# A change to a kernel

A Trainium2 kernel in Tile for eight cores. Each change is traced through the code before it is run; then its result is given, and at the end why.

## The inputs

From the reference program:

~~~python
D_MODEL = 1024
BATCH = 1
SEQ = 512
DEPTH = 1
HEAD_DIM = 64
NORM_EPS = 1e-6
RWKV_HEADS = 8
RWKV_WIDTH = RWKV_HEADS * HEAD_DIM
LORA_DECAY = 64
LORA_AAA = 64
LORA_GATE = 128
RWKV_COLS = 3 * RWKV_WIDTH + LORA_DECAY + LORA_AAA + LORA_GATE
RWKV_SPLITS = (RWKV_WIDTH, 2 * RWKV_WIDTH, 3 * RWKV_WIDTH,
               3 * RWKV_WIDTH + LORA_DECAY, 3 * RWKV_WIDTH + LORA_DECAY + LORA_AAA)
RWKV_GN_EPS = 64e-5
CONV_WIDTH = 512
CONV_K = 3
CONV_COLS = 3 * CONV_WIDTH
ATTN_GROUPS = ((128, 1), (512, 4), (2048, 16))
HEADS_PER_GROUP = 4
ATTN_HEADS = HEADS_PER_GROUP * len(ATTN_GROUPS)
ATTN_WIDTH = ATTN_HEADS * HEAD_DIM
ATTN_COLS = 3 * ATTN_WIDTH
ATTN_OUT_WIDTH = HEADS_PER_GROUP * HEAD_DIM
ALIBI_MAX_EXP = 8.0
N_BRANCH = 3
GATE_COLS = N_BRANCH * D_MODEL
IN_COLS = RWKV_COLS + CONV_COLS + ATTN_COLS + GATE_COLS
IN_SPLITS = (RWKV_COLS, RWKV_COLS + CONV_COLS, RWKV_COLS + CONV_COLS + ATTN_COLS)
D_FF = ((8 * D_MODEL + 767) // 768) * 256
~~~

The reference program's inputs, by name, type and shape, before any split over the cores:

~~~text
x: bfloat16 [1, 512, 1024]
norm_mix_pre: bfloat16 [1, 1024]
norm_mix_post: bfloat16 [1, 1024]
norm_ffn_pre: bfloat16 [1, 1024]
norm_ffn_post: bfloat16 [1, 1024]
w_in: bfloat16 [1, 1024, 8704]
rwkv_mu: bfloat16 [1, 1792]
rwkv_w0: bfloat16 [1, 512]
rwkv_w_up: bfloat16 [1, 64, 512]
rwkv_a0: bfloat16 [1, 512]
rwkv_a_up: bfloat16 [1, 64, 512]
rwkv_g_up: bfloat16 [1, 128, 512]
rwkv_k_k: bfloat16 [1, 512]
rwkv_k_a: bfloat16 [1, 512]
rwkv_r_k: bfloat16 [1, 8, 64]
rwkv_ln_w: bfloat16 [1, 512]
rwkv_ln_b: bfloat16 [1, 512]
conv_w: bfloat16 [1, 3, 512]
w_branch: bfloat16 [1, 1280, 1024]
w_out: bfloat16 [1, 1024, 1024]
w_ffn_in: bfloat16 [1, 1024, 5632]
w_ffn_out: bfloat16 [1, 2816, 1024]
~~~

## The kernel

This version passes the check below. Parts that the changes do not touch are left out, as marked.

~~~python
import math
import ml_dtypes
import numpy as np
import concourse.bass as bass
from concourse import mybir
BF = mybir.dt.bfloat16
F32 = mybir.dt.float32
ACT = mybir.ActivationFunctionType
OP = mybir.AluOpType
AX = mybir.AxisListType
GROUPS = [list(range(8))]
OFF_CONV, OFF_ATT, OFF_GATE = 1792, 3328, 5632
PAD = 16
def input_shard_spec():
    ax = ("core_a", "core_b", "hbm")
    return {
        "x": (None, ax, None),
        "rwkv_w0": (None, ax),
        "rwkv_a0": (None, ax),
        "rwkv_w_up": (None, None, ax),
        "rwkv_a_up": (None, None, ax),
        "rwkv_g_up": (None, None, ax),
# ... lines 23 to 30 left out
def _tables():
# ... lines 32 to 44 left out
    cf = np.concatenate([tri_i, tri_e, np.eye(128, dtype=np.float32), sel], 1).astype(np.float32)
# ... lines 46 to 53 left out
    for pid in range(8):
        h, j = pid // 2, pid % 2
        qi = np.tile(np.arange(128) * 4.0, 2)
        qp = np.repeat(np.array([2 * j, 2 * j + 1], np.float32), 128)
        for g in range(3):
# ... lines 59 to 77 left out
            aug[pid, 9:12, ko:ko + n] = sv
    return cbf, cf, am.astype(bf), aug.astype(bf)
def kernel(tc, ins, outs):
    nc = tc.nc
# ... lines 82 to 87 left out
    G, SP = nc.gpsimd, nc.sync
    vp = nc.vector.partition_id()
    jv = nc.vector.snap((vp % 2) * 2)
    NOSYNC = mybir.DependencyInfo(mybir.DependencyClass.NoSync, mybir.DependencyReason.DATA)
    class InOrder:
        def __init__(self, eng):
            self.eng, self.last = eng, None
        def __getattr__(self, name):
            f = getattr(self.eng, name)
            def call(*a, **kw):
                i = f(*a, **kw)
                if self.last is not None:
                    tc.add_manual_dep(i.ins, self.last.ins.name, NOSYNC, reason="issue order")
                self.last = i
                return i
            return call
    V, S, T = InOrder(nc.vector), InOrder(nc.scalar), InOrder(nc.tensor)
    U16 = mybir.dt.uint16
    F32R = mybir.dt.float32r
    SYNC = mybir.DependencyInfo(mybir.DependencyClass.Sync, mybir.DependencyReason.DATA)
# ... lines 108 to 110 left out
    ):
        cur = [sb]
        def mk(shape, dt, name, **kw):
            return cur[0].tile(shape, dt, name=name, **kw)
        def mkp(shape, dt, name, **kw):
            return sb.tile(shape, dt, name=name, **kw)
        def bank(tag, shape=(128, 512), dt=F32, name="pt"):
            return ps.tile(list(shape), dt, name=name, tag=tag, bufs={"A": 2, "B": 4, "C": 2}[tag])
        mm, tr = T.matmul, T.transpose
        pending, owed = [], [0]
        def fill(n):
            owed[0] += n
            while owed[0] > 0 and pending:
                try:
                    n = next(pending[0])
                except StopIteration:
                    pending.pop(0)
                    continue
                if n is None:
                    break
                owed[0] -= n
        def need(g):
            while g in pending:
                fill(1 - owed[0])
            owed[0] = 0
        p1_cm = tc.sbuf_pool(name="p1", bufs=1)
        cur[0] = p1_cm.__enter__()
# ... lines 138 to 142 left out
        NQ = 2
        TQ = 64 // NQ
        x_own = mkp([64, 1024], BF, "x_own")
        SP.dma_start(out=x_own[:], in_=x[0])
        cbf = mkp([128, 11, 128], BF, "cbf")
        nc.scalar.dma_start(out=cbf[:, 0:4], in_=d_cbf[:, 0:4])
        gn = mkp([32, 128], BF, "gn")
        for n, nm in enumerate(["norm_mix_pre", "norm_mix_post", "norm_ffn_pre", "norm_ffn_post"]):
            (SP if n % 2 else nc.scalar).dma_start(out=gn[n * 8:(n + 1) * 8, :], in_=ins[nm][0].rearrange("(k p) -> k p", p=128))
# ... lines 152 to 180 left out
        cf = mkp([128, 386], F32, "cf")
# ... lines 182 to 190 left out
        H = mk([128, 8, PAD + 512], BF, "H")
# ... lines 192 to 197 left out
        V.tensor_copy(out=identf[:], in_=ident[0:64, 0:64])
# ... lines 199 to 202 left out
        tr(gps[:], gn[:], ident[0:32, 0:32])
        gcol = mkp([128, 32], F32, "gcol")
        def gb(n):
            return gcol[:, n * 8:(n + 1) * 8].unsqueeze(2).to_broadcast([128, 8, 64])
        ssa = mk([64, 1], F32, "ssa")
        V.tensor_tensor(ssa[:], ss0[:, 0:1], ss0[:, 1:2], OP.add)
        ssb0 = mk([64, 1], F32, "ssb0")
        V.tensor_scalar(ssb0[:], ssa[:], 1.0 / 1024, 1e-6, OP.mult, OP.add)
        rs0 = mk([64, 1], F32, "rs0")
        G.tensor_tensor(rs0[:], ssb0[:], mhalf[0:64, 0:1], OP.pow)
        xT = mkp([128, 8, 64], BF, "xT")
        S.copy(xT[:], tp[:])
        V.tensor_copy(out=gcol[:], in_=gps[:])
        xg0 = mk([128, 8, 64], F32, "xg0")
        V.tensor_tensor(xg0[:], tp[:], gb(0), OP.mult)
        def bcast_rows(rr, name):
            dgr = mk([64, 64], F32, name + "_dg")
            V.tensor_scalar(dgr[:], identf[:], rr, None, OP.mult)
            prb = bank("B", (128, 64))
            mm(prb[:], lhsT=ones_f[0:64, :], rhs=dgr[:], start=True, stop=True)
            return prb
        rb0 = bcast_rows(rs0[:], "n0")
        h_own = mk([128, 8, 64], BF, "h_own")
        V.tensor_tensor(h_own[:], xg0[:], rb0[:].unsqueeze(1).to_broadcast([128, 8, 64]), OP.mult)
        with tc.collective(replica_groups=GROUPS, shared_outs=[H[:, :, PAD:]], sems=1) as cc:
            (rv,) = cc.sems
            inc = cc.remote_dma_broadcast_einops(H[:, :, PAD:], h_own[:], remote_sem=rv, repeat="R p k t -> S p k (R t)")
            cc.wait_inc(rv, inc, acquire=[H[:, :, PAD:]])
        def warm(n):
            pw = bank("A")
            for _ in range(n):
                mm(pw[:, 0:128], lhsT=ones_bf[:], rhs=ones_bf[:], start=True, stop=True, skip_group_check=True)
        warm(56)
        gsq = mkp([128, 8, 3], BF, "gsq")
        V.tensor_copy(out=gsq[:, :, 0], in_=ones_bf[:, 0:8])
        gsf = mkp([128, 8], F32, "gsf")
        V.tensor_tensor(gsf[:], gcol[:, 8:16], gcol[:, 8:16], OP.mult)
        V.tensor_copy(out=gsq[:, :, 1], in_=gsf[:])
        V.tensor_tensor(gsq[:, :, 2], gsf[:], gsq[:, :, 1], OP.subtract)
        g12 = mkp([128, 8], F32, "g12")
        V.tensor_tensor(g12[:], gcol[:, 8:16], gcol[:, 16:24], OP.mult)
        xsq = mk([128, 8, 64], BF, "xsq")
        G.tensor_tensor(xsq[:], xT[:], xT[:], OP.mult)
        xg = mkp([128, 8, 64], F32, "xg")
        G.tensor_tensor(xg[:], xT[:], gb(2), OP.mult)
        xg1 = mkp([128, 8, 64], F32, "xg1")
        G.tensor_tensor(xg1[:], xT[:], gb(1), OP.mult)
        pA = bank("B", (TQ, NQ))
        for q in range(NQ):
            for k in range(8):
                mm(pA[:, q:q + 1], lhsT=xsq[:, k, q * TQ:(q + 1) * TQ], rhs=gsq[:, k, 0:1],
                   start=q == 0 and k == 0, stop=q == NQ - 1 and k == 7)
        sA = mkp([TQ, NQ], F32, "sA")
        V.tensor_copy(out=sA[:], in_=pA[:])
        mu_f = mk([128, 2], F32, "mu_f")
        V.tensor_copy(out=mu_f[:], in_=mu_c[:])
        omu = mk([128, 2], F32, "omu")
        V.tensor_scalar(omu[:], mu_f[:], -1.0, 1.0, OP.mult, OP.add)
        wr_f = w_rkv[:].rearrange("p k n c -> p k (n c)")
        for q in range(2):
            ks = slice(q * 4, q * 4 + 4)
            V.tensor_tensor(w2[:, ks], wr_f[:, ks], mu_b[:].rearrange("p n c -> p (n c)").unsqueeze(1).to_broadcast([128, 4, 192]), OP.mult)
            V.tensor_tensor(wr_f[:, ks], wr_f[:, ks], w2[:, ks], OP.subtract)
        seen = mk([128, 1], BF, "seen")
        seen_i = V.tensor_copy(out=seen[:], in_=H[:, 0, PAD:PAD + 1])
        def late(out_, in_):
            d = SP.dma_start(out=out_, in_=in_)
            tc.add_manual_dep(d.ins, seen_i.ins.name, SYNC, reason="behind the gather")
        def cols(off, n):
            return w_in[0, :, bass.ds(off, n)].rearrange("(k p) c -> p k c", p=128)
        late(cbf[:, 4:11], d_cbf[:, 4:11])
        w_xk = mk([128, 8, 2, 64], BF, "w_xk")
# ... lines 275 to 287 left out
        for s, sec in enumerate([1, 0]):
            late(w_conv[:, :, s, :], cols(pid * 64 + (OFF_CONV + sec * 512), 64))
        w_br = mkp([128, 10, 1024], BF, "w_br")
        late(w_br[:, 4:10], ins["w_branch"][0, 512:1280].rearrange("(k p) c -> p k c", p=128))
        late(w_br[:, 0:4], ins["w_branch"][0, 0:512].rearrange("(k p) c -> p k c", p=128))
        w_o = mkp([128, 8, 1024], BF, "w_o")
        late(w_o[:], ins["w_out"][0].rearrange("(k p) c -> p k c", p=128))
        def Hc(k, c, sh=0):
            return H[:, k, PAD - sh + c * 128:PAD - sh + (c + 1) * 128]
        def mb(m, n=2):
            return m.unsqueeze(1).to_broadcast([128, n, 128])
        def bc(ap, n=2):
            return ap.unsqueeze(1).to_broadcast([128, n, 64])
        def bc2(ap):
            return ap.unsqueeze(2).to_broadcast([128, 2, 64])
        tts = [[mk([128, 2, 128], BF, f"tt{n}_{c}") for c in range(4)] for n in range(2)]
        lts = [mk([128, 2, 128], BF, f"lt{c}") for c in range(2)]
        hsel = mk([128, 8, 2, 128], BF, "hsel")
        def hs_(k):
            return hsel[:, k].rearrange("p a b -> p (a b)")
        q1_ = mk([64, 3, 256], BF, "qT")
        k12 = mk([64, 2, 256], BF, "kT12")
# ... lines 310 to 315 left out
        yc_r = mk([64, 8, 32], BF, "yc_r")
        gtr = [mkp([128, 8, 64], BF, f"gtr{n}") for n in range(3)]
        def a2a(dst, src, pat, name):
            with tc.collective(replica_groups=GROUPS, shared_outs=[dst[:]], sems=1, stream=name) as cc:
                (rv,) = cc.sems
                inc = cc.remote_dma_broadcast_einops(dst[:], src[:], remote_sem=rv, rearrange=pat)
                cc.wait_inc(rv, inc, acquire=[dst[:]])
        def g_x():
            px = bank("A")
            for k in range(8):
                mm(px[:], lhsT=w_xk[:, k].rearrange("p a b -> p (a b)"), rhs=H[:, k, PAD:], start=k == 0, stop=k == 7)
                yield 512
            yield None
            S.copy(k0[:], px[64:128])
            S.copy(xcs[:], px[0:64])
        def g_qk():
            for pp in range(2):
                V.tensor_copy(out=hsel[:, :, pp], in_=H[:, :, bass.ds(jv + (PAD + pp), 128, step=4)])
                yield None
            pq = bank("A", (128, 2, 256))
            for n in range(2):
                for k in range(8):
                    mm(pq[:, n], lhsT=w_att[:, k, 2 * n:2 * n + 2].rearrange("p a b -> p (a b)"), rhs=hs_(k),
                       start=(n == 0 and k == 0), stop=(n == 1 and k == 7))
                    yield 256
            yield None
            S.activation(q1_[:, 0], pq[0:64, 0], ACT.Copy, scale=0.125)
            V.tensor_scalar(q1_[:, 1], pq[64:128, 0], 0.125, None, OP.mult)
            S.activation(q1_[:, 2], pq[0:64, 1], ACT.Copy, scale=0.125)
            S.copy(k12[:, 0], pq[64:128, 1])
            pk = bank("A", (64, 512))
            for k in range(8):
                mm(pk[:, 0:256], lhsT=w_att[:, k, 4], rhs=hs_(k), start=k == 0, stop=k == 7)
                yield 256
            yield None
            S.copy(k12[:, 1], pk[:, 0:256])
        def g_v():
            pv = bank("A", (128, 8, 64))
            for c in range(4):
                for k in range(8):
                    mm(pv[:, c], lhsT=Hc(k, c), rhs=w_att[:, k, 5], start=(c == 0 and k == 0), stop=False)
                    yield 64
            for pp in range(2):
                for k in range(8):
                    mm(pv[:, 4 + 2 * pp:6 + 2 * pp], lhsT=hsel[:, k, pp], rhs=w_att[:, k, 6:8], start=False, stop=(pp == 1 and k == 7))
                    yield 128
            yield None
            S.copy(vat[:], pv[:])
        pes, dgs, rls = [None, None], [None, None], [None, None]
        def g_score(pp):
            sl = slice(pp * 128, (pp + 1) * 128)
            sA = bank("C")
            sB = bank("C")
            for g in range(3):
                n = 512 if g == 0 else 128
                o = sA[:] if g == 0 else sB[:, 128 * g - 128:128 * g]
                kt = k0[:] if g == 0 else k12[:, g - 1, sl]
                ka = aug[:, 768:1280] if g == 0 else aug[:, 1024 + 256 * g + pp * 128:1024 + 256 * g + pp * 128 + 128]
                mo = 0 if g == 0 else 384 + 128 * g
                mm(o, lhsT=ident, rhs=amask[:, pp, mo:mo + n], start=g < 2, stop=False)
                mm(o, lhsT=aug[:, g * 256 + pp * 128:g * 256 + pp * 128 + 128], rhs=ka, start=False, stop=False)
                mm(o, lhsT=q1_[:, g, sl], rhs=kt, start=False, stop=g != 1)
                yield 3 * n
            yield None
            nm = mk([128, 3], F32, f"nm{pp}")
            V.tensor_reduce(nm[:, 0:1], sA[:], AX.X, OP.max, negate=True)
            V.tensor_reduce(nm[:, 1:2], sB[:, 0:256], AX.X, OP.max, negate=True)
            V.tensor_tensor(nm[:, 2:3], nm[:, 0:1], nm[:, 1:2], OP.min)
            pe = pes[pp] = mk([128, 768], BF, f"pe{pp}")
            l_ = mk([128, 2], F32, f"l{pp}")
            S.activation(pe[:, 0:512], sA[:], ACT.Exp, bias=nm[:, 2:3], accum_out=l_[:, 0:1])
            S.activation(pe[:, 512:768], sB[:, 0:256], ACT.Exp, bias=nm[:, 2:3], accum_out=l_[:, 1:2])
            rls[pp] = l_
        def g_div(pp):
            yield None
            rl = mk([128, 2], F32, f"rl{pp}")
            V.tensor_tensor(rl[:, 0:1], rls[pp][:, 0:1], rls[pp][:, 1:2], OP.add)
            V.reciprocal(rl[:, 1:2], rl[:, 0:1])
            dgs[pp] = mk([128, 128], BF, f"dg{pp}")
            V.tensor_scalar(dgs[pp][:], ident, rl[:, 1:2], None, OP.mult)
        yc_v = yc_s[:].rearrange("p s (w q) -> p s w q", q=2)
        ptss = [None, None]
        def g_pt(pp):
            pts = ptss[pp] = mk([128, 6, 128], BF, f"pts{pp}")
            for lo, hi in ((0, 4), (4, 6)):
                pt_ps = bank("A", (128, 4, 128))
                for n in range(lo, hi):
                    mm(pt_ps[:, n - lo], lhsT=pes[pp][:, n * 128:(n + 1) * 128], rhs=dgs[pp][:], start=n == lo, stop=n == hi - 1)
                if lo == 0:
                    S.copy(pts[:, lo:hi], pt_ps[:, 0:hi - lo])
                else:
                    V.tensor_copy(out=pts[:, lo:hi], in_=pt_ps[:, 0:hi - lo])
                yield 128 * (hi - lo)
        def g_py(pp):
            py = bank("A", (64, 128))
            for n in range(6):
                vi = n if n < 4 else 4 + 2 * pp + (n - 4)
                mm(py[:], lhsT=vat[:, vi], rhs=ptss[pp][:, n], start=n == 0, stop=n == 5)
            V.tensor_copy(out=yc_v[:, :, :, pp], in_=py[:].rearrange("p (s w) -> p s w", s=8))
            if pp == 1:
                a2a(yc_r, yc_s, "R p S t -> S p R t", "yc")
            yield 768
        def g_conv():
            cvw = mk([64, 3], F32, "cvw")
            V.tensor_copy(out=cvw[:], in_=cvw_b[:])
            u = mk([64, 514], F32, "u")
            G.memset(u[:, 0:2], 0.0)
            p1 = bank("A")
            for k in range(8):
                mm(p1[:], lhsT=w_conv[:, k].rearrange("p a b -> p (a b)"), rhs=H[:, k, PAD:], start=k == 0, stop=k == 7)
                yield 512
            yield None
            bsb = mk([64, 512], F32, "bsb")
            S.copy(bsb[:], p1[64:128])
            V.tensor_tensor(u[:, 2:514], p1[0:64], xcs[:], OP.mult)
            yield None
            v1 = mk([64, 512], F32, "v1", tag="cv", bufs=2)
            S.activation(v1[:], u[:, 2:514], ACT.Copy, scale=cvw[:, 2:3])
            v2 = mk([64, 512], F32, "v2", tag="cv", bufs=2)
            V.scalar_tensor_tensor(v2[:], u[:, 1:513], cvw[:, 1:2], v1[:], OP.mult, OP.add)
            v3 = mk([64, 512], F32, "v3", tag="cv", bufs=2)
            V.scalar_tensor_tensor(v3[:], u[:, 0:512], cvw[:, 0:1], v2[:], OP.mult, OP.add)
            G.tensor_tensor(yb_s[:], v3[:].rearrange("p (s t) -> p s t", s=8),
                            bsb[:].rearrange("p (s t) -> p s t", s=8), OP.mult)
            a2a(yb_r, yb_s, "R p S t -> S p R t", "yb")
        def g_gate(n):
            pg = bank("A")
            for k in range(8):
                mm(pg[:], lhsT=w_gate[:, k, n], rhs=H[:, k, PAD:], start=k == 0, stop=k == 7)
                yield 512
            yield None
            tgt = mk([128, 512], F32, f"tgt{n}", tag="tgt", bufs=2)
            S.activation(tgt[:], pg[:], ACT.Tanh, scale=0.5)
            gts = mk([128, 8, 64], BF, f"gts{n}")
            G.tensor_scalar(gts[:], tgt[:].rearrange("p (s t) -> p s t", s=8), 0.5, 0.5, OP.mult, OP.add)
            a2a(gtr[n], gts, "R p S t -> S p R t", f"gate{n}")
        def part(g, n):
            for _ in range(n):
                x_ = next(g, None)
                yield x_
        def g_lora(n):
            pl = bank("A")
            for k in range(8):
                mm(pl[:], lhsT=w_lora[:, k, n * 128:(n + 1) * 128], rhs=H[:, k, PAD:], start=k == 0, stop=k == 7)
                yield 512
            t1, xm = lmx[n], lxm[n]
            if n:
                yield None
            S.activation(t1[:], pl[:], ACT.Copy, scale=omu[:, n:n + 1])
            if n:
                yield None
            V.scalar_tensor_tensor(xm[:, 1:512], pl[:, 0:511], mu_f[:, n:n + 1], t1[:, 1:512], OP.mult, OP.add)
            V.tensor_copy(out=xm[:, 0:1], in_=t1[:, 0:1])
            if n == 1:
                sgl = mk([128, 512], BF, "sgl")
                S.activation(t1[:], xm[:], ACT.Tanh, scale=0.5)
                G.tensor_scalar(sgl[:], t1[:], 0.5, 0.5, OP.mult, OP.add)
                late_gate.append(sgl)
                yield None
        late_gate = []
        gsb = mk([128, 4, 64], F32, "gsb")
        def g_g():
            gtm = bank("A", (128, 4, 64))
            for c in range(4):
                mm(gtm[:, c], lhsT=late_gate[0][:, c * 128:(c + 1) * 128], rhs=g_up[:], start=c == 0, stop=c == 3)
            yield 256
            yield None
            S.copy(gsb[:], gtm[:])
# ... lines 484 to 497 left out
        def g_rkv(c):
            hf, c2 = c // 2, c % 2
            if c2 == 0:
                prs[hf] = bank("B", (128, 2, 256))
            pr = prs[hf]
            for k in range(8):
                mm(pr[:, c2, 0:192], lhsT=Hc(k, c), rhs=wr_f[:, k], start=(c2 == 0 and k == 0), stop=False)
                yield 192
                mm(pr[:, c2, 0:192], lhsT=Hc(k, c, 1), rhs=w2[:, k], start=False, stop=(c2 == 1 and k == 7))
                yield 192
        def kk_norm(hf):
            h2s = slice(hf * 2, hf * 2 + 2)
            pr = prs[hf]
            V.tensor_tensor(kk0[:, h2s], pr[:, :, 64:128], bc(prm[:, 0]), OP.mult)
            S.activation(kksq[:, h2s], kk0[:, h2s], ACT.Square)
            V.tensor_reduce(kks[:, h2s], kksq[:, h2s], AX.X, OP.add)
            V.tensor_scalar(kksm[:, h2s], kks[:, h2s], 1e-12, None, OP.max)
            G.tensor_tensor(kinv[:, h2s], kksm[:, h2s], mhalf[:, 0:2], OP.pow)
        def kk_scale(hf):
            h2s = slice(hf * 2, hf * 2 + 2)
            S.copy(rkvs[:, h2s], prs[hf][:, :, 0:192])
            V.tensor_tensor(kkn[:, h2s], kk0[:, h2s], bc2(kinv[:, h2s]), OP.mult)
            V.scalar_tensor_tensor(a_tm[:, h2s, 0:64], kkn[:, h2s], -1.0, eie[:, 1, h2s], OP.mult, OP.mult)
            V.tensor_tensor(bkr[:, 0, h2s], kka[:, h2s], kkn[:, h2s], OP.mult)
# ... lines 522 to 526 left out
        V.tensor_copy(out=lwa[64:128], in_=lxm[0][64:128])
        owed[0] = 0
# ... lines 529 to 536 left out
        lw = mk([128, 4, 64], F32R, "lw")
# ... lines 538 to 543 left out
        cum = bank("B", (128, 2, 4, 64))
        mm(cum[:, 1], lhsT=cf[:, 128:256].bitcast(F32R), rhs=lw[:], start=True, stop=False)
        mm(cum[:, 0], lhsT=cf[:, 0:128].bitcast(F32R), rhs=lw[:], start=False, stop=True)
        eie = mk([128, 2, 4, 64], F32, "eie")
        eni = mk([128, 4, 64], F32, "eni")
        S.activation(eie[:, 1], cum[:, 1], ACT.Exp)
        S.activation(eni[:], cum[:, 0], ACT.Exp, scale=-1.0)
        kka = mk([128, 4, 64], F32, "kka")
        V.tensor_tensor(kka[:], a_[:], eni[:], OP.mult)
        kk_scale(0)
        need(rk[2])
        zcs, plts = [None, None], [None, None]
        def z_mul(lv, hf):
            zs = mk([128, 2, 128], BF, f"zs{lv}_{hf}", tag=f"zs{hf}", bufs=2)
            V.tensor_tensor(zs[:], zcs[hf][:], mb(cbf[:, 3 + lv]), OP.mult)
            return zs
        def gram_t(hf):
            h2s = slice(hf * 2, hf * 2 + 2)
            pab = bank("B", (64, 2, 2, 128), BF)
            for c2 in range(2):
                tr(pab[:, 0, c2], a_tm[:, hf * 2 + c2, 0:64], ident)
                tr(pab[:, 1, c2], bkr[:, 0, hf * 2 + c2], ident)
            V.tensor_copy(out=cm[:, 0:2, h2s], in_=pab[:])
        def gram_l(hf):
            zcs[hf] = bank("C", (128, 2, 128))
            for c2 in range(2):
                c = hf * 2 + c2
                mm(zcs[hf][:, c2], lhsT=cm[:, 0, c], rhs=cm[:, 1, c], start=c2 == 0, stop=c2 == 1)
            plts[hf] = bank("A", (128, 2, 128))
            for c2 in range(2):
                c = hf * 2 + c2
                mm(plts[hf][:, c2], lhsT=cm[:, 1, c], rhs=cm[:, 0, c], start=c2 == 0, stop=c2 == 1)
        fill(1000)
        gram_t(0)
        need(rk[3])
        kk_norm(1)
        S.activation(eie[:, 0], cum[:, 0], ACT.Exp)
        kan = mk([128, 4, 64], F32, "kan")
        G.tensor_scalar(kan[:], a_[:], -1.0, None, OP.add)
        G.tensor_tensor(kan[:], kan[:], bc(prm[:, 1], 4), OP.mult)
        def g_kr():
            G.tensor_scalar(kan[:], kan[:], 1.0, None, OP.add)
            G.tensor_tensor(kp[:], kan[:], rkvs[:, :, 64:128], OP.mult)
            G.tensor_tensor(bkr[:, 1], kp[:], eni[:], OP.mult)
            G.tensor_tensor(bkr[:, 2], rkvs[:, :, 0:64], eie[:, 0], OP.mult)
            yield None
            V.tensor_reduce(vsum[:], rkvs[:, :, 128:192], AX.X, OP.add)
            vmean = mk([128, 4], F32, "vmean")
            V.tensor_scalar(vmean[:], vsum[:], 1.0 / 64, None, OP.mult)
            G.tensor_tensor(v_tm[:], rkvs[:, :, 128:192], vmean[:].unsqueeze(2).to_broadcast([128, 4, 64]), OP.subtract)
            pkr = bank("A", (64, 2, 4, 128), BF)
            for c in range(4):
                tr(pkr[:, 0, c], bkr[:, 1, c], ident)
                tr(pkr[:, 1, c], bkr[:, 2, c], ident)
                yield 256
            yield None
            S.copy(cm[:, 2], pkr[:, 0])
            V.tensor_copy(out=cm[:, 3], in_=pkr[:, 1])
            yield None
        mpq = mk([128, 3, 4, 128], BF, "mpq")
        def g_mpq():
            for n, (li, ri, msk) in enumerate([(2, 0, sut), (1, 3, sui), (2, 3, sui)]):
                pm = bank("A", (128, 4, 128))
                for c in range(4):
                    mm(pm[:, c], lhsT=cm[:, li, c], rhs=cm[:, ri, c], start=c == 0, stop=c == 3)
                    yield 128
                yield None
                V.tensor_tensor(mpq[:, n], pm[:], mb(msk, 4), OP.mult)
        def g_mv():
            pmv = bank("A", (128, 4, 64))
            for c in range(4):
                mm(pmv[:, c], lhsT=mpq[:, 0, c], rhs=v_tm[:, c], start=c == 0, stop=c == 3)
            yield 256
            yield None
            S.copy(a_tm[:, :, 64:128], pmv[:])
        w_g, w_mv = g_g(), g_mv()
        scores = [g_score(0), g_score(1)]
        gates = [g_gate(n) for n in range(3)]
        conv = g_conv()
        pending += [g_lora(1), g_kr(), g_mpq(), w_g, w_mv, g_x(), g_qk(), g_v(), scores[0], conv, g_div(0), scores[1],
                    gates[1], g_pt(0), g_div(1), part(gates[0], 4), g_py(0), g_pt(1), gates[0]]
        owed[0] = 0
        tps = [None] * 4
        gram_l(0)
        fill(1500)
        zz = [None] * 2
        zz[0] = z_mul(0, 0)
        V.tensor_tensor(lts[0][:], plts[0][:], mb(sut), OP.mult)
        kk_scale(1)
        fill(1000)
        gram_t(1)
        fill(1200)
        gram_l(1)
        zz[1] = z_mul(0, 1)
        V.tensor_tensor(lts[1][:], plts[1][:], mb(sut), OP.mult)
        fill(600)
        for c in range(4):
            tps[c] = bank("B", (128, 2, 128))
            mm(tps[c][:], lhsT=ident, rhs=ident.unsqueeze(1).to_broadcast([128, 2, 128]), start=True, stop=False, skip_group_check=True)
        for lv in range(7):
            dst = tts[lv % 2]
            for hf in range(2):
                if lv:
                    zcs[hf] = bank("C", (128, 2, 128))
                    for c2 in range(2):
                        tcur = tts[(lv + 1) % 2][hf * 2 + c2]
                        mm(zcs[hf][:, c2], lhsT=lts[hf][:, c2], rhs=tcur[:, 0], start=c2 == 0, stop=c2 == 1)
                    zz[hf] = z_mul(lv, hf)
                    fill(450)
            for hf in range(2):
                for c2 in range(2):
                    c = hf * 2 + c2
                    told = tts[(lv + 1) % 2][c][:, 1] if lv else ident
                    if lv < 6:
                        mm(tps[c][:, 0], lhsT=told, rhs=zz[hf][:, c2], start=False, stop=False, skip_group_check=True)
                    mm(tps[c][:, 1], lhsT=zz[hf][:, c2], rhs=told, start=False, stop=True, skip_group_check=True)
                    lo = 0 if lv < 6 else 1
                    if c2 == 0:
                        S.copy(dst[c][:, lo:2], tps[c][:, lo:2])
                    else:
                        V.tensor_copy(out=dst[c][:, lo:2], in_=tps[c][:, lo:2])
                fill(450)
        tfin = tts[0]
        dps = bank("A", (64, 4, 2))
        for c in range(4):
            mm(dps[:, c], lhsT=lw[:, c].bitcast(F32), rhs=cf[:, 384:386], start=c == 0, stop=c == 3)
        dd = mk([64, 4, 2], F32, "dd")
        S.activation(dd[:], dps[:], ACT.Exp)
        fsc = mk([64, 3], F32, "fsc")
        V.tensor_tensor(fsc[:], dd[:, 0:3, 0], dd[:, 1:4, 1], OP.mult)
        b1 = mk([128, 4, 64], F32, "b1", tag="bb", bufs=2)
        G.tensor_tensor(b1[:], rkvs[:, :, 0:64], bc(prm[:, 2], 4), OP.mult)
        b2 = mk([128, 4, 64], F32, "b2", tag="bb", bufs=2)
        G.tensor_tensor(b2[:], b1[:], kp[:], OP.mult)
        bs = mk([128, 4], F32, "bs")
        V.tensor_reduce(bs[:], b2[:], AX.X, OP.add)
        b3 = mk([128, 4, 64], F32, "b3", tag="bb", bufs=2)
        G.tensor_tensor(b3[:], rkvs[:, :, 128:192], bs[:].unsqueeze(2).to_broadcast([128, 4, 64]), OP.mult)
        b4 = mk([128, 4, 64], F32, "b4", tag="bb", bufs=2)
        G.tensor_tensor(b4[:], b3[:], bc(prm[:, 4], 4), OP.add)
        need(w_mv)
        wu = mk([128, 4, 128], BF, "wu")
        for hf in range(2):
# ... lines 687 to 689 left out
            V.tensor_copy(out=wu[:, hf * 2:hf * 2 + 2], in_=xps[:])
            fill(300)
        st = mk([64, 3, 64], BF, "st")
        g_ps = bank("B", (64, 2, 64))
        def state(c):
            hp = bank("B", (64, 64))
            mm(hp[:], lhsT=bkr[:, 1, c], rhs=v_tm[:, c], start=True, stop=False)
            mm(hp[:], lhsT=bkr[:, 0, c], rhs=wu[:, c, 64:128], start=False, stop=c == 0)
            if c:
                mm(hp[:], lhsT=gt[:, c - 1], rhs=st[:, c - 1], start=False, stop=True)
            V.tensor_scalar(st[:, c], hp[:], fsc[:, c:c + 1], None, OP.mult)
        state(0)
        for c in range(1, 3):
            mm(g_ps[:, c - 1], lhsT=ident[0:64, 0:64], rhs=ident[0:64, 0:64], start=c == 1, stop=False)
        for c in range(1, 3):
            mm(g_ps[:, c - 1], lhsT=wu[:, c, 0:64], rhs=bkr[:, 0, c], start=False, stop=c == 2)
        gt = mk([64, 2, 64], BF, "gt")
        S.copy(gt[:], g_ps[:])
        f_ps = bank("B", (64, 3, 128))
        for c in range(3):
            mm(f_ps[:, c], lhsT=ident[0:64, 0:64], rhs=cm[:, 3, c + 1], start=c == 0, stop=False)
            mm(f_ps[:, c], lhsT=wu[:, c + 1, 0:64], rhs=mpq[:, 1, c + 1], start=False, stop=c == 2)
        ft = mk([64, 3, 128], BF, "ft")
        S.copy(ft[:], f_ps[:])
        state(1)
        yps = bank("B", (128, 4, 64))
        for c in range(4):
            mm(yps[:, c], lhsT=mpq[:, 2, c], rhs=v_tm[:, c], start=c == 0, stop=False)
        for c in range(4):
            mm(yps[:, c], lhsT=mpq[:, 1, c], rhs=wu[:, c, 64:128], start=False, stop=False)
        mm(yps[:, 1], lhsT=ft[:, 0], rhs=st[:, 0], start=False, stop=False)
        state(2)
        mm(yps[:, 2], lhsT=ft[:, 1], rhs=st[:, 1], start=False, stop=False)
        fill(600)
        mm(yps[:, 3], lhsT=ft[:, 2], rhs=st[:, 2], start=False, stop=True)
        need(w_g)
        bong = mk([128, 4, 64], F32, "bong")
        G.tensor_tensor(bong[:], b4[:], gsb[:], OP.mult)
        lng = mk([128, 4, 64], F32, "lng")
        G.tensor_tensor(lng[:], gsb[:], bc(prm[:, 3], 4), OP.mult)
        ysq = mk([128, 4, 64], F32, "ysq")
        S.activation(ysq[:], yps[:], ACT.Square)
        yvar = mk([128, 4], F32, "yvar")
        V.tensor_reduce(yvar[:], ysq[:], AX.X, OP.add)
        yvt = mk([128, 4], F32, "yvt")
        V.tensor_scalar(yvt[:], yvar[:], 1.0 / 64, 64e-5, OP.mult, OP.add)
        yl = mk([128, 4, 64], F32, "yl")
        V.tensor_tensor(yl[:], yps[:], lng[:], OP.mult)
        yrs = mk([128, 4], F32, "yrs")
        G.tensor_tensor(yrs[:], yvt[:], mhalf[:], OP.pow)
        yn = mk([128, 4, 64], F32, "yn")
        V.tensor_tensor(yn[:], yl[:], yrs[:].unsqueeze(2).to_broadcast([128, 4, 64]), OP.mult)
        ya_tm = mk([128, 4, 64], BF, "ya_tm")
        V.tensor_tensor(ya_tm[:], yn[:], bong[:], OP.add)
        fill(4500)
        pya = bank("B", (64, 512), BF)
        for c in range(4):
            tr(pya[:, c * 128:(c + 1) * 128], ya_tm[:, c], ident)
        ya_s = mk([64, 8, 64], BF, "ya_s")
        V.tensor_copy(out=ya_s[:], in_=pya[:].rearrange("p (s t) -> p s t", s=8))
        ya_r = mk([64, 8, 64], BF, "ya_r")
        a2a(ya_r, ya_s, "R p S t -> S p R t", "ya")
        while pending:
            fill(10 ** 6)
        yt = mkp([128, 10, 64], BF, "yt")
        for b in range(2):
            V.tensor_copy(out=yt[b * 64:(b + 1) * 64, 4:8], in_=yb_r[:, b::2])
            V.tensor_copy(out=yt[b * 64:(b + 1) * 64, 0:4], in_=ya_r[:, b::2])
        po = bank("B", (128, 8, 64))
        mixed = [mkp([128, 8, 64], BF, f"mixed{n}") for n in range(3)]
        def branch(n, k0_, k1_):
            pbk = bank("A", (128, 8, 64))
            for m in range(8):
                for k in range(k0_, k1_):
                    mm(pbk[:, m], lhsT=w_br[:, k, m * 128:(m + 1) * 128], rhs=yt[:, k],
                       start=(m == 0 and k == k0_), stop=(m == 7 and k == k1_ - 1))
            V.tensor_tensor(mixed[n][:], pbk[:], gtr[n][:], OP.mult)
        def project(n, first, last):
            for m in range(8):
                for k in range(8):
                    mm(po[:, m], lhsT=w_o[:, k, m * 128:(m + 1) * 128], rhs=mixed[n][:, k],
                       start=(first and m == 0 and k == 0), stop=(last and m == 7 and k == 7))
        branch(1, 4, 8)
        pending.append(gates[2])
        need(gates[2])
        pending.append(g_py(1))
        fill(1)
        project(1, True, False)
        branch(0, 0, 4)
        project(0, False, False)
        for b in range(2):
            for j in range(2):
                src = yc_r[:].rearrange("p (h b j) (w q) -> p h b j w q", b=2, j=2, q=2)
                dst = yt[b * 64:(b + 1) * 64, 8:10].rearrange("p h (w j q) -> p h w j q", j=2, q=2)
                V.tensor_copy(out=dst[:, :, :, j], in_=src[:, :, b, j])
        branch(2, 8, 10)
        warm(10)
        project(2, False, True)
        p1_cm.__exit__(None, None, None)
        p2_cm = tc.sbuf_pool(name="p2", bufs=1, reuse_waits="tile")
        cur[0] = p2_cm.__enter__()
        w_f1 = mk([128, 8, 704], BF, "w_f1")
        for n in range(2):
            SP.dma_start(out=w_f1[:, :, n * 352:(n + 1) * 352],
                         in_=ins["w_ffn_in"][0, :, bass.ds(pid * 352 + n * 2816, 352)].rearrange("(k p) c -> p k c", p=128))
        w_f2 = mk([128, 3, 1024], BF, "w_f2")
        SP.dma_start(out=w_f2[:, 0:2], in_=ins["w_ffn_out"][0, 0:256, :].rearrange("(k p) c -> p k c", p=128))
        SP.dma_start(out=w_f2[0:96, 2], in_=ins["w_ffn_out"][0, 256:352, :])
        def colsum(dst, src, w):
            n = w.shape[2]
            for q in range(NQ):
                for k in range(8):
                    mm(dst[:, q, 0:n], lhsT=src[:, k, q * TQ:(q + 1) * TQ], rhs=w[:, k],
                       start=q == 0 and k == 0, stop=q == NQ - 1 and k == 7)
        def small(name, n=NQ):
            return mk([TQ, n], F32, name)
        def bcast(rr, name):
            prb = bank("B", (128, 64))
            dgr = mk([TQ, NQ, TQ], F32, name + "_dg")
            for q in range(NQ):
                V.tensor_scalar(dgr[:, q], identf[0:TQ, 0:TQ], rr[:, q:q + 1], None, OP.mult)
            for q in range(NQ):
                mm(prb[:, q * TQ:(q + 1) * TQ], lhsT=ones_f[0:TQ, :], rhs=dgr[:, q], start=q == 0, stop=q == NQ - 1)
            return prb
        def tqs(q):
            return slice(q * TQ, (q + 1) * TQ)
        def tb(ap):
            return ap.unsqueeze(1).to_broadcast([128, 8, ap.shape[1]])
        xog = mk([128, 8, 64], BF, "xog")
        osq = mk([128, 8, 64], BF, "osq")
        S.activation(osq[:], po[:], ACT.Square)
        V.tensor_tensor(xog[:], po[:], xg1[:], OP.mult)
        pS = bank("A", (TQ, NQ, 4))
        colsum(pS, osq, gsq[:])
        pB = bank("A", (TQ, NQ, 4))
        colsum(pB, xog, gsq[:, :, 0:1])
        s1 = small("s1")
        V.tensor_scalar(s1[:], pS[:, :, 0], 1.0 / 1024, 1e-6, OP.mult, OP.add)
        r1 = small("r1")
        G.tensor_tensor(r1[:], s1[:], mhalf[0:TQ, 0:NQ], OP.pow)
        ogg = mk([128, 8, 64], F32, "ogg")
        V.tensor_tensor(ogg[:], po[:], g12[:].unsqueeze(2).to_broadcast([128, 8, 64]), OP.mult)
        sC = small("sC")
        V.tensor_reduce(sC[:], pS[:, :, 1:3], AX.X, OP.add)
# ... lines 834 to 848 left out
        def pre(q):
            V.tensor_tensor(hh[q][:], ogg[:, :, tqs(q)], tb(rb1[:, tqs(q)]), OP.mult)
            V.tensor_tensor(hh2[q][:], hh[q][:], xg[:, :, tqs(q)], OP.add)
# ... lines 852 to 868 left out
        def ffn_in(q):
            for m in range(3):
                n = rows[m]
                pf = bank("AAB"[m], (128, 2, 8, TQ))
                for gu in range(2):
                    for k in range(8):
                        mm(pf[0:n, gu], lhsT=w_f1[:, k, gu * 352 + m * 128:gu * 352 + m * 128 + n], rhs=H2[q][:, :, k],
                           start=gu == 0 and k == 0, stop=gu == 1 and k == 7)
                th = mk([128, 8, TQ], F32, f"th{q}{m}", tag="th", bufs=2)
                S.activation(th[0:n], pf[0:n, 0], ACT.Tanh, scale=0.5)
                sg = mk([128, 8, TQ], F32, f"sg{q}{m}", tag="sg", bufs=2)
                V.scalar_tensor_tensor(sg[0:n], th[0:n], 1.0, pf[0:n, 0], OP.add, OP.mult)
                V.scalar_tensor_tensor(acts[q][0:n, m], sg[0:n], 0.5, pf[0:n, 1], OP.mult, OP.mult)
        def residual(q):
            for hf in range(2):
                pt_ = bank("C", (TQ, 4, 128))
                for k in range(4):
                    mm(pt_[:, k], lhsT=og[:, hf * 4 + k, tqs(q)], rhs=ident, start=k == 0, stop=k == 3)
                cs = slice(hf * 512, hf * 512 + 512)
                V.scalar_tensor_tensor(x1[:, q, cs], pt_[:].rearrange("p a b -> p (a b)"), r1[:, q:q + 1], x_tok[:, q, cs], OP.mult, OP.add)
        frs = [None] * NQ
        def ffn_out(q):
            fo = mk([128, 8, 8, TQ], BF, f"fo{q}")
            for mp in range(4):
                pfo = bank("B", (128, 2, 8, TQ))
                for mi in range(2):
                    m = mp * 2 + mi
                    for k in range(3):
                        mm(pfo[:, mi], lhsT=w_f2[0:rows[k], k, m * 128:(m + 1) * 128], rhs=acts[q][0:rows[k], k],
                           start=mi == 0 and k == 0, stop=mi == 1 and k == 2)
                dst = fo[:, :, mp * 2:mp * 2 + 2].rearrange("p s m t -> p m s t")
                if mp % 2 == 0:
                    S.copy(dst, pfo[:])
                else:
                    V.tensor_copy(out=dst, in_=pfo[:])
            frs[q] = mk([128, 8, 8, TQ], BF, f"fr{q}")
            a2a(frs[q], fo, "R p S m t -> S p R m t", f"fo{q}")
        fts = [None] * NQ
        r3s = [None] * NQ
        def reduce(q):
            pz = bank("A", (128, 8, TQ))
            for r in range(8):
                mm(pz[:], lhsT=ident, rhs=frs[q][:, r], start=r == 0, stop=r == 7)
            sq = mk([128, 8, TQ], BF, f"fsq{q}")
            S.activation(sq[:], pz[:], ACT.Square)
            fg = mk([128, 8, TQ], BF, f"fg{q}")
            V.tensor_tensor(fg[:], pz[:], gcol[:, 24:32].unsqueeze(2).to_broadcast([128, 8, TQ]), OP.mult)
            pN = bank("A", (TQ, 1))
            for k in range(8):
                mm(pN[:], lhsT=sq[:, k], rhs=gsq[:, k, 0:1], start=k == 0, stop=k == 7)
            s3 = mk([TQ, 1], F32, f"s3{q}")
            V.tensor_scalar(s3[:], pN[:], 1.0 / 1024, 1e-6, OP.mult, OP.add)
            r3 = r3s[q] = mk([TQ, 1], F32, f"r3{q}")
            G.tensor_tensor(r3[:], s3[:], mhalf[0:TQ, 0:1], OP.pow)
            fts[q] = [bank("B", (TQ, 4, 128)) for _ in range(2)]
            for hf in range(2):
                for k in range(4):
                    mm(fts[q][hf][:, k], lhsT=fg[:, hf * 4 + k], rhs=ident, start=k == 0, stop=k == 3)
        def finish(q):
            xo = mk([TQ, 1024], BF, f"xo{q}")
            for hf in range(2):
                cs = slice(hf * 512, hf * 512 + 512)
                V.scalar_tensor_tensor(xo[:, cs], fts[q][hf][:].rearrange("p a b -> p (a b)"), r3s[q][:], x1[:, q, cs], OP.mult, OP.add)
            XO = mk([TQ, 8, 1024], BF, f"XO{q}")
            with tc.collective(replica_groups=GROUPS, shared_outs=[XO[:]], sems=1, stream=f"xo{q}") as cc:
                (rv,) = cc.sems
                inc = cc.remote_dma_broadcast_einops(XO[:], xo[:], remote_sem=rv, repeat="R p c -> S p R c")
                cc.wait_inc(rv, inc, acquire=[XO[:]])
            SP.dma_start(out=out[0].rearrange("(r q p) c -> q p r c", r=8, q=NQ)[q], in_=XO[:])
        ffn_in(0)
        ffn_in(1)
        ffn_out(0)
        ffn_out(1)
        residual(0)
        residual(1)
        warm(16)
        reduce(0)
        finish(0)
        warm(16)
        reduce(1)
        finish(1)
        p2_cm.__exit__(None, None, None)
~~~

## The check

Each version is built for the chip and then run in the instruction-level simulator with its race detector on. The run must end, and the outputs must be finite and agree with the reference within bounds. A version can fail by a data race, a semaphore race, a deadlock, NaN or inf, wrong values, a read of memory that it has not written, or a refusal by the build. The simulator fills memory that was never written with NaN and refuses most reads of bytes that still belong to an earlier tile. Tile gives a tile its slot at its first write; tiles of one tag take their slots in the order in which the code first writes them, while other ready work may be reordered; a deadlock over slots is found when the kernel is built.

## Change 1, to the kernel above

~~~diff
--- before.py
+++ after.py
@@ -119,7 +119,7 @@
         mm, tr = T.matmul, T.transpose
         pending, owed = [], [0]
         def fill(n):
-            owed[0] += n
+            owed[0] = min(owed[0], 0) + n
             while owed[0] > 0 and pending:
                 try:
                     n = next(pending[0])
@@ -247,13 +247,7 @@
         G.tensor_tensor(xg[:], xT[:], gb(2), OP.mult)
         xg1 = mkp([128, 8, 64], F32, "xg1")
         G.tensor_tensor(xg1[:], xT[:], gb(1), OP.mult)
-        pA = bank("B", (TQ, NQ))
-        for q in range(NQ):
-            for k in range(8):
-                mm(pA[:, q:q + 1], lhsT=xsq[:, k, q * TQ:(q + 1) * TQ], rhs=gsq[:, k, 0:1],
-                   start=q == 0 and k == 0, stop=q == NQ - 1 and k == 7)
         sA = mkp([TQ, NQ], F32, "sA")
-        V.tensor_copy(out=sA[:], in_=pA[:])
         mu_f = mk([128, 2], F32, "mu_f")
         V.tensor_copy(out=mu_f[:], in_=mu_c[:])
         omu = mk([128, 2], F32, "omu")
@@ -328,10 +322,11 @@
             yield None
             S.copy(k0[:], px[64:128])
             S.copy(xcs[:], px[0:64])
-        def g_qk():
+        def g_hsel():
             for pp in range(2):
                 V.tensor_copy(out=hsel[:, :, pp], in_=H[:, :, bass.ds(jv + (PAD + pp), 128, step=4)])
                 yield None
+        def g_qk():
             pq = bank("A", (128, 2, 256))
             for n in range(2):
                 for k in range(8):
@@ -449,6 +444,15 @@
             gts = mk([128, 8, 64], BF, f"gts{n}")
             G.tensor_scalar(gts[:], tgt[:].rearrange("p (s t) -> p s t", s=8), 0.5, 0.5, OP.mult, OP.add)
             a2a(gtr[n], gts, "R p S t -> S p R t", f"gate{n}")
+        def g_sq():
+            pA = bank("A", (TQ, NQ))
+            for q in range(NQ):
+                for k in range(8):
+                    mm(pA[:, q:q + 1], lhsT=xsq[:, k, q * TQ:(q + 1) * TQ], rhs=gsq[:, k, 0:1],
+                       start=q == 0 and k == 0, stop=q == NQ - 1 and k == 7)
+            yield 256
+            yield None
+            V.tensor_copy(out=sA[:], in_=pA[:])
         def part(g, n):
             for _ in range(n):
                 x_ = next(g, None)
@@ -586,20 +590,18 @@
             G.tensor_tensor(kp[:], kan[:], rkvs[:, :, 64:128], OP.mult)
             G.tensor_tensor(bkr[:, 1], kp[:], eni[:], OP.mult)
             G.tensor_tensor(bkr[:, 2], rkvs[:, :, 0:64], eie[:, 0], OP.mult)
-            yield None
             V.tensor_reduce(vsum[:], rkvs[:, :, 128:192], AX.X, OP.add)
             vmean = mk([128, 4], F32, "vmean")
             V.tensor_scalar(vmean[:], vsum[:], 1.0 / 64, None, OP.mult)
             G.tensor_tensor(v_tm[:], rkvs[:, :, 128:192], vmean[:].unsqueeze(2).to_broadcast([128, 4, 64]), OP.subtract)
+            yield None
             pkr = bank("A", (64, 2, 4, 128), BF)
             for c in range(4):
                 tr(pkr[:, 0, c], bkr[:, 1, c], ident)
                 tr(pkr[:, 1, c], bkr[:, 2, c], ident)
                 yield 256
-            yield None
             S.copy(cm[:, 2], pkr[:, 0])
             V.tensor_copy(out=cm[:, 3], in_=pkr[:, 1])
-            yield None
         mpq = mk([128, 3, 4, 128], BF, "mpq")
         def g_mpq():
             for n, (li, ri, msk) in enumerate([(2, 0, sut), (1, 3, sui), (2, 3, sui)]):
@@ -620,19 +622,22 @@
         scores = [g_score(0), g_score(1)]
         gates = [g_gate(n) for n in range(3)]
         conv = g_conv()
-        pending += [g_lora(1), g_kr(), g_mpq(), w_g, w_mv, g_x(), g_qk(), g_v(), scores[0], conv, g_div(0), scores[1],
-                    gates[1], g_pt(0), g_div(1), part(gates[0], 4), g_py(0), g_pt(1), gates[0]]
+        gx, kr, mpqs = g_x(), g_kr(), g_mpq()
+        pending += [part(kr, 1), g_lora(1), part(gx, 4), part(kr, 4), gx, kr, part(gates[1], 2), part(mpqs, 5), part(gates[1], 2),
+                    part(mpqs, 5), part(gates[1], 2), mpqs, g_hsel(), gates[1], w_g, w_mv, part(conv, 4), g_qk(), conv, g_sq(),
+                    g_v(), scores[0], part(gates[0], 4), g_div(0), scores[1], gates[0], g_pt(0), part(gates[2], 4),
+                    g_div(1), g_py(0), gates[2], g_pt(1)]
         owed[0] = 0
         tps = [None] * 4
         gram_l(0)
-        fill(1500)
+        fill(1000)
         zz = [None] * 2
         zz[0] = z_mul(0, 0)
         V.tensor_tensor(lts[0][:], plts[0][:], mb(sut), OP.mult)
         kk_scale(1)
+        fill(2500)
+        gram_t(1)
         fill(1000)
-        gram_t(1)
-        fill(1200)
         gram_l(1)
         zz[1] = z_mul(0, 1)
         V.tensor_tensor(lts[1][:], plts[1][:], mb(sut), OP.mult)
@@ -640,6 +645,13 @@
         for c in range(4):
             tps[c] = bank("B", (128, 2, 128))
             mm(tps[c][:], lhsT=ident, rhs=ident.unsqueeze(1).to_broadcast([128, 2, 128]), start=True, stop=False, skip_group_check=True)
+        dps = bank("A", (64, 4, 2))
+        for c in range(4):
+            mm(dps[:, c], lhsT=lw[:, c].bitcast(F32), rhs=cf[:, 384:386], start=c == 0, stop=c == 3)
+        dd = mk([64, 4, 2], F32, "dd")
+        S.activation(dd[:], dps[:], ACT.Exp)
+        fsc = mk([64, 3], F32, "fsc")
+        V.tensor_tensor(fsc[:], dd[:, 0:3, 0], dd[:, 1:4, 1], OP.mult)
         for lv in range(7):
             dst = tts[lv % 2]
             for hf in range(2):
@@ -649,7 +661,7 @@
                         tcur = tts[(lv + 1) % 2][hf * 2 + c2]
                         mm(zcs[hf][:, c2], lhsT=lts[hf][:, c2], rhs=tcur[:, 0], start=c2 == 0, stop=c2 == 1)
                     zz[hf] = z_mul(lv, hf)
-                    fill(450)
+                    fill(512)
             for hf in range(2):
                 for c2 in range(2):
                     c = hf * 2 + c2
@@ -662,15 +674,8 @@
                         S.copy(dst[c][:, lo:2], tps[c][:, lo:2])
                     else:
                         V.tensor_copy(out=dst[c][:, lo:2], in_=tps[c][:, lo:2])
-                fill(450)
+                fill(512)
         tfin = tts[0]
-        dps = bank("A", (64, 4, 2))
-        for c in range(4):
-            mm(dps[:, c], lhsT=lw[:, c].bitcast(F32), rhs=cf[:, 384:386], start=c == 0, stop=c == 3)
-        dd = mk([64, 4, 2], F32, "dd")
-        S.activation(dd[:], dps[:], ACT.Exp)
-        fsc = mk([64, 3], F32, "fsc")
-        V.tensor_tensor(fsc[:], dd[:, 0:3, 0], dd[:, 1:4, 1], OP.mult)
         b1 = mk([128, 4, 64], F32, "b1", tag="bb", bufs=2)
         G.tensor_tensor(b1[:], rkvs[:, :, 0:64], bc(prm[:, 2], 4), OP.mult)
         b2 = mk([128, 4, 64], F32, "b2", tag="bb", bufs=2)
@@ -699,18 +704,21 @@
                 mm(hp[:], lhsT=gt[:, c - 1], rhs=st[:, c - 1], start=False, stop=True)
             V.tensor_scalar(st[:, c], hp[:], fsc[:, c:c + 1], None, OP.mult)
         state(0)
+        fill(256)
         for c in range(1, 3):
             mm(g_ps[:, c - 1], lhsT=ident[0:64, 0:64], rhs=ident[0:64, 0:64], start=c == 1, stop=False)
         for c in range(1, 3):
             mm(g_ps[:, c - 1], lhsT=wu[:, c, 0:64], rhs=bkr[:, 0, c], start=False, stop=c == 2)
         gt = mk([64, 2, 64], BF, "gt")
         S.copy(gt[:], g_ps[:])
+        fill(256)
         f_ps = bank("B", (64, 3, 128))
         for c in range(3):
             mm(f_ps[:, c], lhsT=ident[0:64, 0:64], rhs=cm[:, 3, c + 1], start=c == 0, stop=False)
             mm(f_ps[:, c], lhsT=wu[:, c + 1, 0:64], rhs=mpq[:, 1, c + 1], start=False, stop=c == 2)
         ft = mk([64, 3, 128], BF, "ft")
         S.copy(ft[:], f_ps[:])
+        fill(256)
         state(1)
         yps = bank("B", (128, 4, 64))
         for c in range(4):
@@ -718,9 +726,10 @@
         for c in range(4):
             mm(yps[:, c], lhsT=mpq[:, 1, c], rhs=wu[:, c, 64:128], start=False, stop=False)
         mm(yps[:, 1], lhsT=ft[:, 0], rhs=st[:, 0], start=False, stop=False)
+        fill(512)
         state(2)
         mm(yps[:, 2], lhsT=ft[:, 1], rhs=st[:, 1], start=False, stop=False)
-        fill(600)
+        fill(512)
         mm(yps[:, 3], lhsT=ft[:, 2], rhs=st[:, 2], start=False, stop=True)
         need(w_g)
         bong = mk([128, 4, 64], F32, "bong")
@@ -741,7 +750,7 @@
         V.tensor_tensor(yn[:], yl[:], yrs[:].unsqueeze(2).to_broadcast([128, 4, 64]), OP.mult)
         ya_tm = mk([128, 4, 64], BF, "ya_tm")
         V.tensor_tensor(ya_tm[:], yn[:], bong[:], OP.add)
-        fill(4500)
+        fill(6000)
         pya = bank("B", (64, 512), BF)
         for c in range(4):
             tr(pya[:, c * 128:(c + 1) * 128], ya_tm[:, c], ident)
@@ -756,35 +765,39 @@
             V.tensor_copy(out=yt[b * 64:(b + 1) * 64, 4:8], in_=yb_r[:, b::2])
             V.tensor_copy(out=yt[b * 64:(b + 1) * 64, 0:4], in_=ya_r[:, b::2])
         po = bank("B", (128, 8, 64))
-        mixed = [mkp([128, 8, 64], BF, f"mixed{n}") for n in range(3)]
         def branch(n, k0_, k1_):
             pbk = bank("A", (128, 8, 64))
             for m in range(8):
                 for k in range(k0_, k1_):
                     mm(pbk[:, m], lhsT=w_br[:, k, m * 128:(m + 1) * 128], rhs=yt[:, k],
                        start=(m == 0 and k == k0_), stop=(m == 7 and k == k1_ - 1))
-            V.tensor_tensor(mixed[n][:], pbk[:], gtr[n][:], OP.mult)
-        def project(n, first, last):
+            return pbk
+        def project(src, first, last):
             for m in range(8):
                 for k in range(8):
-                    mm(po[:, m], lhsT=w_o[:, k, m * 128:(m + 1) * 128], rhs=mixed[n][:, k],
+                    mm(po[:, m], lhsT=w_o[:, k, m * 128:(m + 1) * 128], rhs=src[:, k],
                        start=(first and m == 0 and k == 0), stop=(last and m == 7 and k == 7))
-        branch(1, 4, 8)
-        pending.append(gates[2])
-        need(gates[2])
+        mixed = [mkp([128, 8, 64], F32, f"mixed{n}") for n in range(2)]
+        mix01 = mkp([128, 8, 64], BF, "mix01")
+        mix2 = mkp([128, 8, 64], BF, "mix2")
+        pb1 = branch(1, 4, 8)
+        V.tensor_tensor(mixed[1][:], pb1[:], gtr[1][:], OP.mult)
         pending.append(g_py(1))
         fill(1)
-        project(1, True, False)
-        branch(0, 0, 4)
-        project(0, False, False)
+        pb0 = branch(0, 0, 4)
+        V.tensor_tensor(mixed[0][:], pb0[:], gtr[0][:], OP.mult)
+        V.tensor_tensor(mix01[:], mixed[0][:], mixed[1][:], OP.add)
         for b in range(2):
             for j in range(2):
                 src = yc_r[:].rearrange("p (h b j) (w q) -> p h b j w q", b=2, j=2, q=2)
                 dst = yt[b * 64:(b + 1) * 64, 8:10].rearrange("p h (w j q) -> p h w j q", j=2, q=2)
                 V.tensor_copy(out=dst[:, :, :, j], in_=src[:, :, b, j])
-        branch(2, 8, 10)
         warm(10)
-        project(2, False, True)
+        project(mix01, True, False)
+        pb2 = branch(2, 8, 10)
+        V.tensor_tensor(mix2[:], pb2[:], gtr[2][:], OP.mult)
+        warm(10)
+        project(mix2, False, True)
         p1_cm.__exit__(None, None, None)
         p2_cm = tc.sbuf_pool(name="p2", bufs=1, reuse_waits="tile")
         cur[0] = p2_cm.__enter__()
@@ -936,15 +949,14 @@
                 cc.wait_inc(rv, inc, acquire=[XO[:]])
             SP.dma_start(out=out[0].rearrange("(r q p) c -> q p r c", r=8, q=NQ)[q], in_=XO[:])
         ffn_in(0)
+        residual(0)
         ffn_in(1)
         ffn_out(0)
+        residual(1)
         ffn_out(1)
-        residual(0)
-        residual(1)
-        warm(16)
         reduce(0)
+        warm(12)
         finish(0)
-        warm(16)
         reduce(1)
         finish(1)
         p2_cm.__exit__(None, None, None)
~~~

### Trace

1. Hunks in order.
 - `fill`: `owed[0] = min(owed[0], 0) + n`, so positive credit is dropped.
 - `pA`, its matmuls and its copy into `sA` leave the prologue (tag B) and become `g_sq` (tag A). `sA` stays a persistent tile.
 - `g_qk` loses its `hsel` copies to a new `g_hsel`.
 - `g_kr`: the first `yield None` moves below `vsum`, `vmean` and `v_tm`. Two later `yield None` lines go.
 - `pending` is rebuilt with `part(...)` pieces, starting at `part(kr, 1)`. Fill amounts change around `kk_scale(1)`, `gram_t(1)` and `gram_l(1)`.
 - `dps`, `dd` and `fsc` move ahead of the level loop (tag A).
 - Fill amounts change in the level loop and the state section, and 4500 becomes 6000.
 - Branch mixing: `mixed` becomes F32 x2, and `mix01` and `mix2` are new. `gates[2]` moves into the main list. There are two projections instead of three.
 - Tail: `residual` calls and `warm` are reordered.

2. `fill` and `need`. Question: can `need` now spin for ever? `need` calls `fill(1 - owed[0])`. With owed = -60, `min(-60,0) + 61 = 1`, and one step runs. With owed = 1 after a None break, `fill(0)` gives 0 and runs nothing, then `fill(1)` gives 1 and runs. With owed = 500, the first call gives -499 and the second gives -499 + 500 = 1. Every second call at worst makes progress, so there is no spin.

3. `pA`. `xsq` and `gsq` are written in the prologue before `g_sq` is ever listed. `sA` is written inside `g_sq`, and `while pending: fill(10 ** 6)` drains the list before the p2 code where `sA` could be used. The one printed consumer region, lines 834 to 848, is left out but lies after the drain. The lines between the old and new place of the copy show no read of `sA`.

4. `g_hsel`. It comes before `g_qk` and `g_v` in the list, so both `hsel` halves are traced before `hs_(k)` is read.

5. `g_kr` and the list, by hand. Just before, `need(rk[3])` has emptied the list through `rk[3]`, `kk_norm(1)` has run, and `owed[0] = 0`. Then come `gram_l(0)` and `fill(1000)`, with owed = 1000. The first newly listed entry is `part(kr, 1)`. Its `next(g, None)` runs `g_kr` from its start to its first yield:
 - `G.tensor_scalar(kan[:], kan[:], 1.0, ...)`
 - `G.tensor_tensor(kp[:], kan[:], rkvs[:, :, 64:128], OP.mult)`
 - two more products into `bkr`, the second from `rkvs[:, :, 0:64]`
 - `V.tensor_reduce(vsum[:], rkvs[:, :, 128:192], ...)`, `vmean`, and `v_tm`.
 It then yields None, and `fill` breaks.

6. Question: who has written `rkvs` by then? The printed writer is `S.copy(rkvs[:, h2s], prs[hf][:, :, 0:192])` in `kk_scale(hf)`, with `h2s = slice(hf*2, hf*2+2)`. `kk_scale(0)` was called before `need(rk[2])`, so chunks 0 and 1 are there. `kk_scale(1)`, which writes chunks 2 and 3, is called after `fill(1000)`, `z_mul(0, 0)` and the `lts[0]` product. The reads take `rkvs[:, :, ...]`, all four chunks. Chunks 2 and 3 are read before any printed line writes them.

7. Could ordering by Tile rescue it? Dependencies follow program order as traced. A read traced before the write becomes a write-after-read edge: `kk_scale(1)` waits for these reads, not the reverse. The reorder of ready work cannot cross that edge.

8. How did the earlier version avoid this? Its list began with `g_lora(1)`, which yields 512 eight times. `fill(1500)` gives 1500 - 3*512 = -36 and stops after three matmuls. `kk_scale(1)` ran next, so `g_kr` came later. The move to the front removed that distance.

9. Could something else stand ahead in `pending`? The list is a FIFO and `need(rk[3])` has consumed everything up to `rk[3]`. The appends in left-out lines 484 to 497 and 522 to 526 are not visible; an entry behind `rk[3]` would be needed to absorb 1000 of credit, and nothing printed appends one there. A hidden initial fill of `rkvs` cannot be seen either, and would in any case give wrong numbers instead of the real chunks.

10. Consequence. `kp[:, 2:4]`, `bkr[:, 1, 2:4]`, `bkr[:, 2, 2:4]`, `vsum[:, 2:4]` and `v_tm[:, 2:4]` come from unwritten bytes of `rkvs`, and nothing recomputes them. They feed `state(2)`, `yps` and the branch output.

11. Tag A (two slots), remaining list. `g_lora(1)` holds `pl` while `gram_l(1)` takes the other slot for `plts[1]`, freed by the `lts[1]` product. `fill(600)` ends at a None with `pl` still open, and `dps` takes the slot `plts[1]` had. `dd` reads it on ScalarE before the later `S.activation` of `pl`, so order is consistent.
 Then `part(gx, 4)` opens `px` and `part(kr, 4)` opens `pkr`: exactly two. `gx` and `kr` both end before `part(gates[1], 2)`. `pg` and one `pm` are open together. Each next `pm` is taken after the mask product of the former, since `part(mpqs, 5)` ends on the None and the following piece begins with that product. `part(conv, 4)` with `g_qk` holds `p1` and `pq`, and `pk` follows the copies of `pq`. `part(gates[0], 4)` overlaps only tag C scores. `part(gates[2], 4)` overlaps `g_py(0)`. No third bank is ever open.

12. `fsc` moved. `lw` and `cf` are written earlier, and `state` uses `fsc` later. This is settled by order.

13. Mixing. `mixed[1]` and `mixed[0]` are F32 SBUF outputs with one PSUM input each (`pb1`, `pb0`), within the limit of one PSUM tensor input on VectorE that the Trainium skill's PSUM page gives. `mix01` is BF16, as the matmul operand `w_o` is. `po` starts in `project(mix01, True, False)` and ends in `project(mix2, False, True)`. `gtr[2]` is sent by `gates[2]` before the drain ends. `fill(1)` after the drain gives owed = 1, so `g_py(1)` runs and sends `yc`.

14. Tail. `residual(0)` after `ffn_in(0)` uses tag C, which `ffn_in` does not. `x1` is written before `finish` reads it. Nothing printed breaks here.

15. Weighing. One fault stands, and on the printed lines it is met on every schedule: `g_kr` reads `rkvs` chunks 2 and 3 ahead of `kk_scale(1)`. The first thing met is the read of never-written SBUF. A NaN report is the nearest rival. The forecast is a failure by a read of memory not written.

Verdict before the run: it reads memory that it has not written, or goes out of bounds (chance of passing: 4 in 100).

### Result

The version read memory that it had not written, or went out of bounds.

~~~text
concourse.bass_interp.WorkerFailure: Worker process crashed during simulation: 1 (exit code 1), 2 (exit code 1), 3 (exit code 1), 4 (exit code 1), 5 (exit code 1), 6 (exit code 1), 7 (exit code 1), 8 (exit code 1)
Worker 1 raised RuntimeError: Attempt to read data for sbuf tensor rkvs_338 (id: 82) accessed memory that's partially uninitialized
(The other workers' errors are in this exception's `raised`, and on stderr.)
~~~

## Trying a fix

Steps 5 and 6 found this fault: the message names `rkvs`, "partially uninitialized", which fits chunks 2 and 3 missing. A repair can trace `kk_scale(1)` before `part(kr, 1)` is first advanced. Moving `fill(1000)` below it does so and keeps the list and the early Pool work.

~~~diff
--- before.py
+++ after.py
@@ -631,9 +631,9 @@
         tps = [None] * 4
         gram_l(0)
-        fill(1000)
         zz = [None] * 2
         zz[0] = z_mul(0, 0)
         V.tensor_tensor(lts[0][:], plts[0][:], mb(sut), OP.mult)
         kk_scale(1)
+        fill(1000)
         fill(2500)
         gram_t(1)
~~~

All four chunks of `rkvs` are now written before `g_kr` reads them. The first fill still stops at the None of `part(kr, 1)`, and `fill(2500)` still starts from 2500, so TensorE's order and the tag A count of two stay. No tile is added. What remains is a later fault that the crash hid, in the rebuilt list, the mixing or the tail; a recount of the list found none, so passing is likely. Chance of passing: 85 in 100.

The patched version passed the check.

The run confirms that the order of `kk_scale(1)` before `part(kr, 1)` cures the read; the patched version was not run on a chip. The patch gives up the head start of `g_kr`'s first stretch over `z_mul(0, 0)` and the `lts[0]` product, work that could not stand there while it read all four chunks. The other hunks passed only together, so none is proven alone.

## Why change 1 failed

The rule comes from the code and the message: a read traced before its write gets no wait on that write. In the first kernel `g_lora(1)`, which stood ahead of `g_kr`, kept the reads behind `kk_scale(1)`.

A chip would be harmed too (not run): by the code's dataflow, chunks 2 and 3 of `kp` and `v_tm` would be built from whatever SBUF held.

The trace in hindsight. Steps 5 and 6 decided it, and "partially" in the message fits the half that they count. Step 9 asks too much of a hidden entry: it need not absorb 1000 of credit, since one that yielded None would have stopped `fill(1000)` as well, whatever its cost. The failing result settles the doubt in step 9 about a hidden entry or a hidden fill: neither saved the read. Step 11's "No third bank is ever open" also leans on left-out lines, where the bank of `xps` is taken, and step 14 leans on left-out lines for `og` and `x_tok`; the patched version passed with both as they stand.

To carry over. When a generator moves to the front of a fill list, or a yield inside it moves later, run the credit by hand up to each writer called outside the list, and check that every slice the generator reads has been written by then.
